# A change to a kernel

A Trainium2 kernel in raw Bass. Each change is traced through the code before it is run; then its result is given, and at the end why.

## The inputs

From the reference program:

~~~python
D_MODEL = 1024
BATCH = 1
SEQ = 512
DEPTH = 1
N_HEADS = 8
HEAD_DIM = 128
ATTN_WIDTH = N_HEADS * HEAD_DIM
ROPE_THETA = 10000.0
IDX_HEADS = 8
IDX_DIM = 64
IDX_TOPK_MAX = 256
Q_BLOCK = 32
SGU_GROUPS = 8
SGU_WIDTH = 1024
SGU_GROUP_DIM = SGU_WIDTH // SGU_GROUPS
CHUNK = 128
N_GROUPS = 4
EXPERTS_PER_GROUP = 8
N_EXPERTS = N_GROUPS * EXPERTS_PER_GROUP
TOP_K_INNER = 2
D_EXPERT = 256
NORM_EPS = 1e-6
SPLIT_SIZES = (ATTN_WIDTH, ATTN_WIDTH, ATTN_WIDTH,
               IDX_HEADS * IDX_DIM, IDX_DIM, IDX_HEADS,
               SGU_WIDTH, SGU_WIDTH,
               D_MODEL, D_MODEL)
D_IN_PROJ = sum(SPLIT_SIZES)
N_META = 16
BLOCK = 128
LEAD_PAD = BLOCK - N_META
SB_HEAD_DIM = 64
SB_WIDTH = D_MODEL // 2
SB_HEADS = SB_WIDTH // SB_HEAD_DIM
HG_HEAD_DIM = 128
HG_WIDTH = D_MODEL - SB_WIDTH
HG_HEADS = HG_WIDTH // HG_HEAD_DIM
MIX_WIDTH = SB_WIDTH + HG_WIDTH
IN_SPLITS = [SB_WIDTH, SB_WIDTH, SB_WIDTH, HG_WIDTH, HG_WIDTH, HG_WIDTH, HG_WIDTH]
EPS = 1e-6
def setup_inputs(seed=0):
    out = dict(first_inputs(seed))
    for name, value in second_inputs(seed + 1).items():
        if name != "x":
            out[name + "_2"] = value
    return out
def setup_inputs(seed=0):
    import zlib
    import numpy as np
    out = dict(_drawn_inputs(seed))
    spreads = {}
    factors = {'sgu_norm_g': 3.725,
     'b_router_group': 2.747,
     'sb_gain_2': 10.021,
     'hg_gain_2': 17.275,
     'b_router_group_2': 14.6,
     'b_router_expert_2': 24.56,
     'g_final_2': 7.452,
     'b_router_expert': 6.842,
     'g_ffn_2': 5.787}
    for name, (base, spread) in spreads.items():
        noise = np.random.default_rng([zlib.crc32(name.encode()), seed]).standard_normal(out[name].shape)
        drawn = base * np.exp(spread * noise) if base else spread * noise
        out[name] = __import__('jax').numpy.asarray(drawn.astype(out[name].dtype))
    for name, factor in factors.items():
        out[name] = (out[name] * factor).astype(out[name].dtype)
    return out
~~~

## The kernel

This version passes the check below. Parts that the changes do not touch are left out, as marked.

~~~python
import concourse.bass as bass
from concourse import mybir
from contextlib import ExitStack
import numpy as np
F32 = mybir.dt.float32
F32R = mybir.dt.float32r
I32 = mybir.dt.int32
U32 = mybir.dt.uint32
ALU = mybir.AluOpType
ACT = mybir.ActivationFunctionType
AX = mybir.AxisListType
P = 128
D = 1024
SEQ = 512
NT = SEQ // P
KC = D // P
# ... lines 17 to 24 left out
EPS = 1e-6
NEG = -1.0e30
TAKEN = -3.0e38
NT2 = NT + 1
# ... lines 29 to 34 left out
RING = 3
TILE = 4096
HALF_TILE = TILE // 2
CONST_COLS = {}
def constant_table():
    parts = []
# ... lines 41 to 46 left out
    row, col = i[:, None], i[None, :]
# ... lines 48 to 69 left out
    return np.ascontiguousarray(np.concatenate(parts, axis=1).astype(np.float32))
# ... lines 71 to 73 left out
        self.index, self.reader = {}, []
    def add(self, key, reader):
        assert key not in self.index, key
        self.index[key] = len(self.reader)
        self.reader.append(reader)
# ... lines 79 to 100 left out
STREAM1 = (["qi", "sv0", "sv1", "su0", "su1", "ga0", "ga1", "wa0", "wa1", "q0", "q1", "k0", "k1", "v0", "v1",
            "gb0", "gb1", "wb0", "wb1", "wo0", "wo1"])
STREAM2 = ["sbq", "sbk", "sbv", "hi", "hq", "hg", "hf", "wo2_0", "wo2_1"]
PAIRS = NE // 2
def first_block_units():
# ... lines 106 to 152 left out
    for m in range(KC):
        u.add(("wb", m), "dve")
# ... lines 155 to 162 stand in the diff
    return u
FIRST_T = [max(s, 1) - 1 for s in range(NT2)]
STICK_W = [SEQ - P * f for f in FIRST_T]
STICK_AT = [sum(STICK_W[:s]) for s in range(NT2)]
STICK = sum(STICK_W)
def second_block_units():
# ... lines 169 to 176 stand in the diff
        u.add(("sbk", m), "act")
    u.add("sbk_meta", "act")
    for t in range(NT2):
# ... lines 180 to 209 left out
    for k in range(KC):
        u.add(("mT", k), "dve")
# ... lines 212 to 219 stand in the diff
    return u
def build(nc, x_in, pos_in, consts_in, g1_in, stream_a, kiwi_in, sgug_in, sguw_in, sgub_in, g2_in, wr_in, br_in,
          we_in, we_out, meta_in_dram, lb_in, gmix_in, stream_b, sbg_in, hgg_in, gffn_in, wr2_in, br2_in,
          wg2_in, wu2_in, wd2_in, gfin_in, gf_in, out, upto=99):
    ctx = ExitStack()
    with ctx:
        def sb(name, shape, dt=F32):
            return ctx.enter_context(nc.sbuf_tensor(name, shape, dt))
        def sem(name):
            return ctx.enter_context(nc.semaphore(name))
        def dram(name, shape, dt=F32):
            return nc.dram_tensor(name, shape, dt, kind="Internal").ap()
        bank = [ctx.enter_context(nc.psum_tensor(f"bank{i}", [P, 512], F32)) for i in range(BANKS)]
# ... lines 233 to 241 left out
        ring, ring_place = zip(*[sb_and_place(f"ring{i}", [P, TILE]) for i in range(RING)])
        arena, arena_place = sb_and_place("arena", [P, 7 * TILE])
        misc, misc_place = sb_and_place("misc", [P, 4096])
        def c(name, rows=P):
            a, b = CONST_COLS[name]
            return cst[0:rows, a:b]
        def at(base, start, shape, dt=F32):
            size = int(np.prod(shape))
            v = base[:, start:start + size]
            if dt is not F32:
                v = v.bitcast(dt)
            if len(shape) == 2:
                v = v.rearrange("p (a b) -> p a b", b=shape[1])
            if len(shape) == 3:
                v = v.rearrange("p (a b c) -> p a b c", b=shape[1], c=shape[2])
            return v
        def big(n, shape):
            return at(arena, n * TILE, shape)
        xnT = big(0, [KC, SEQ])
# ... lines 261 to 300 left out
        ssq = sb("ssq", [P, 16])
        rstd = sb("rstd", [P, 48])
# ... lines 303 to 322 left out
        weights = [sem(f"weights{i}") for i in range(RING)]
        weights_split = sem("weights_split")
        half_used = sem("half_used")
        kiwi_split = sem("kiwi_split")
# ... lines 327 to 334 stand in the diff
        var_ready = sem("var_ready"); vn_ready = sem("vn_ready")
        vn_scaled = sem("vn_scaled")
# ... lines 337 to 349 left out
        routed = sem("routed"); router_in = sem("router_in"); exp_in = sem("exp_in"); exp_out = sem("exp_out")
# ... lines 351 to 414 left out
        moes = [Moe(0, 2, 4), Moe(1, 4, 2)]
# ... lines 416 to 519 left out
        def moe_act(act, m):
# ... lines 521 to 524 left out
            with act.Fori(0, NE // STEPS) as it:
                for j in range(STEPS):
# ... lines 527 to 531 left out
                    nc.scalar.copy(m.y[0:SLOTS, q, 0:512], bank[6][0:SLOTS, :]).then_inc(m.y_free_act, 1)
# ... lines 533 to 537 left out
            with act.Fori(0, OVER) as v:
                with act.If(v < n_over):
# ... lines 540 to 542 left out
                    act.wait_ge(m.over_y, v * 2 + 1)
# ... lines 544 to 550 stand in the diff
                V.tensor_tensor(m.actT[:, q, 0:m.F, :].rearrange("p f s -> p (f s)"), m.sg[:, q, 0:w],
                                bank[4 + q][:, 0:w], ALU.mult).then_inc(ready, 1)
            def tokens(e, q):
                dve.wait_ge(m.tr_done, e)
                V.tensor_copy(m.xgT[:, q, :, :].rearrange("p k s -> p (k s)"), bank[q][:, :])\
                    .then_inc(m.xgT_ready, 1)
            def experts(it, is_last):
                for j in range(STEPS):
                    q = j % 2
                    dve.wait_ge(m.h_done, it * (2 * STEPS) + (2 * j + 2))
                    dve.wait_ge(m.sg_ready, it * STEPS + (j + 1))
                    hidden(q, m.act_ready)
                    if not (is_last and j == STEPS - 1):
                        tokens(it * STEPS + (STEPS + j + 2), 1 - q)
                    dve.wait_ge(m.y_done, it * (2 * STEPS) + (2 * j + 2))
                    dve.wait_ge(m.y_stored[q], it * (8 * STEPS) + 16 * (j // 2 + 1))
                    V.tensor_copy(m.y[0:SLOTS, q, 512:1024], bank[7][0:SLOTS, :]).then_inc(m.y_free_dve, 1)
            tokens(STEPS + 1, 0)
            with dve.Fori(0, NE // STEPS - 1) as it:
                experts(it, False)
            experts(NE // STEPS - 1, True)
            n_over = dve.value_load(m.over[0:1, 0:1], min_val=0, max_val=OVER)
            with dve.Fori(0, OVER) as v:
                with dve.If(v < n_over):
                    dve.wait_ge(m.y_stored[0], 8 * NE + 16)
                    dve.wait_ge(m.over_tr, v + 1)
                    V.tensor_copy(m.xgT[:, 0, :, :].rearrange("p k s -> p (k s)"), bank[0][:, :])\
                        .then_inc(m.over_xgT, 1)
                    dve.wait_ge(m.over_h, v * 2 + 2)
                    dve.wait_ge(m.over_sg, v + 1)
                    hidden(0, m.over_act)
                    dve.wait_ge(m.over_y, v * 2 + 2)
                    V.tensor_copy(m.y[0:SLOTS, 0, 512:1024], bank[7][0:SLOTS, :]).then_inc(m.over_y_dve, 1)
                    dve.wait_ge(m.over_stored, v * 16 + 16)
                    alone(dve)
            for n in range(2 * NT):
                k, t = n % 2, n // 2
                dve.wait_ge(gather_in[n % 4], 16 * (n // 4 + 1) + 32 * m.b)
                if k == 1:
# ... lines 590 to 596 stand in the diff
            with pool.Fori(0, NE // STEPS) as it:
                for j in range(STEPS):
                    pool.wait_ge(m.tr_done, it * STEPS + (j + 1))
                    G.tensor_copy(m.index[:, j:j + 1], m.table[:, bass.ds(it * STEPS + j, 1)])\
                        .then_inc(m.index_copied, 1)
                    pool.wait_ge(m.index_copied, it * STEPS + (j + 1))
                    alone(pool)
                    G.indirect_dma_start(m.xg[0:SLOTS, j, :], None, m.xn_rows[:, :],
                                         bass.IndirectOffsetOnAxis(ap=m.index[:, j:j + 1], axis=0))\
                        .then_inc(xg_in[j], 16)
            pool.wait_ge(routed, 2 * m.b + 2)
            pool.wait_ge(m.table_cleared, 16)
# ... lines 609 to 614 stand in the diff
                with pool.If(v < n_over):
                    pool.wait_ge(m.tr_done, NE + STEPS)
                    pool.dma_start(m.index[:, 0:1], m.slot_token[bass.ds(v * SLOTS + NE * SLOTS, SLOTS), :])\
                        .then_inc(m.over_in, 16)
                    pool.wait_ge(m.over_in, v * 32 + 16)
                    alone(pool)
                    G.indirect_dma_start(m.xg[0:SLOTS, 0, :], None, m.xn_rows[:, :],
                                         bass.IndirectOffsetOnAxis(ap=m.index[:, 0:1], axis=0))\
                        .then_inc(m.over_in, 16)
                    pool.wait_ge(m.over_stored, v * 16 + 16)
                    alone(pool)
            for q in range(2):
                pool.wait_ge(m.y_stored[q], 8 * NE + 16)
            for n in range(2 * NT):
                k, t = n % 2, n // 2
                if n >= 4:
                    pool.wait_ge(m.moe_added, n - 3)
# ... lines 632 to 668 stand in the diff
            chosen = at(arena, 3 * TILE + 3584, [NT, NE])
            for t in range(NT):
                for s in range(t + 1):
                    last = nc.tensor.matmul(r[:, t * NE:(t + 1) * NE], c("tri_lt") if s == t else c("ones"),
                                            chosen[:, s, :], start=(s == 0), stop=(s == t))
            for s in range(NT):
                last = nc.tensor.matmul(r[:, NT * NE:(NT + 1) * NE], c("ones"), chosen[:, s, :],
                                        start=(s == 0), stop=(s == NT - 1))
            end(last)
            r = begin("slots")
            pe.wait_ge(exp_in, 3 * m.b + 3)
            for n in range(2 * NT):
# ... lines 681 to 687 stand in the diff
            nc.scalar.activation(m.ework[1], m.ework[1], ACT.Exp).then_inc(exp_out, 1)
        for m in moes:
            m.in_slot = at(arena, 3 * TILE, [2 * NT, SLOTS])
            m.tagged = at(arena, 3 * TILE + 2 * NT * SLOTS, [2 * NT, NE])
            m.ework = (at(arena, 3 * TILE + 3400, [NT, NG]), at(arena, 3 * TILE + 3416, [NT]))
        def router_dve(dve, m, unit, read, then, wait_read):
            V = nc.vector
            at3 = [3 * TILE + 2 * NT * (SLOTS + NE)]
            def tmp(*shape):
                v = at(arena, at3[0], list(shape))
# ... lines 698 to 710 stand in the diff
            read(V.tensor_tensor(logits, b[:, 0:NT * w].rearrange("p (t w) -> p t w", w=w),
                                 m.br[:, None, :].broadcast_to([P, NT, w]), ALU.add))
            wait_read(dve, "router")
# ... lines 714 to 726 left out
            V.tensor_tensor(m.ework[0], gl, bc(gbest, NG), ALU.subtract).then_inc(exp_in, 1)
# ... lines 728 to 799 left out
        block2_in = sem("block2_in")
        meta_cleared = sem("meta_cleared"); meta_in = sem("meta_in")
        x_normed = sem("x_normed")
# ... lines 803 to 810 left out
        result = sem("result")
        high_ready = sem("high_ready")
        base2 = 5376
# ... lines 814 to 820 stand in the diff
        sbk = at(arena, base2 + 7168, [4, L2])
        hq = at(arena, base2 + 9728, [HGH, SEQ])
        hk = at(arena, base2 + 11776, [HGH, L2])
        bc = at(arena, base2 + 14336, [HGH, L2])
# ... lines 825 to 834 left out
        squares = at(arena, 0, [NT, D])
        sb_gain = at(misc, 0, [512]); hg_gain = at(misc, 512, [512])
# ... lines 837 to 844 stand in the diff
            if name in ("sbk", "hf"):
                return name + "_meta"
            if name in ("sbv", "hi"):
                return (name, NT2 - 1)
            return (name, NT - 1) if name == "hg" else ("wo2", int(name[-1]), NT - 1)
        def wait_read2(eng, key):
            who, reads = U2.read_count(key)
            eng.wait_ge(read_by2[who], reads)
        block = ctx.enter_context(nc.Block())
        def wait_read(eng, key):
            who, reads = U.read_count(key)
            eng.wait_ge(read_by[who], reads)
# ... lines 857 to 862 left out
        def _(sp):
# ... lines 864 to 869 left out
            sp.dma_start(sgu_b[:, :, :], sgub_in[None, :, :].broadcast_to([P, GROUPS, P])).then_inc(sgu_in, 16)
# ... lines 871 to 878 left out
            for n in range(2 * len(STREAM1)):
                if n >= RING:
# ... lines 881 to 883 left out
                    else:
                        sp.wait_ge(psum_filled, U.filled(last_unit(STREAM1[old // 2])))
                sp.dma_start(ring_raw[n % RING], stream_a[n // 2, :, (n % 2) * HALF_TILE:(n % 2 + 1) * HALF_TILE])\
                    .then_inc(weights[n % RING], 16)
# ... lines 888 to 896 left out
            sp.wait_ge(psum_filled, U.filled(("wo", 1, NT - 1)))
# ... lines 898 to 900 left out
            sp.wait_ge(routed, 2 * m.b + 2)
# ... lines 902 to 908 stand in the diff
            sp.wait_ge(m.y_done, 2 * NE)
            first = 2 * len(STREAM1)
            for n in range(first, first + 2 * len(STREAM2)):
                old = n - RING
                if n == first + RING:
                    for t in range(NT):
                        sp.wait_ge(x_normed, t + 1)
# ... lines 916 to 925 left out
                half = slice((n % 2) * HALF_TILE, (n % 2 + 1) * HALF_TILE)
                sp.dma_start(ring_raw[n % RING], stream_b[(n - first) // 2, :, half]).then_inc(weights[n % RING], 16)
# ... lines 928 to 944 left out
        def _(pe):
            def begin(key, w=512):
                who, reads = U.read_before(key)
                if who:
                    pe.wait_ge(read_by[who], reads)
                return bank[U.bank(key)]
            def end(ins):
                ins.then_inc(psum_filled, 1)
            def transposes(key, sources):
                b = begin(key)
                for j, s in enumerate(sources):
                    last = nc.tensor.transpose(b[:, j * P:(j + 1) * P], s, c("ident"))
                end(last)
# ... lines 958 to 1044 left out
            for h in range(HEADS + 1):
# ... lines 1046 to 1050 left out
                if h >= 1:
# ... lines 1052 to 1059 left out
                    for s in range(NT):
                        last = nc.tensor.matmul(b[:, s * P:SEQ], v_rows[:, s, g * HD:(g + 1) * HD],
# ... lines 1062 to 1085 left out
            def transposes2(key, sources):
                b = begin2(key)
                for j, s in enumerate(sources):
                    last_ = nc.tensor.transpose(b[:, j * P:(j + 1) * P], s, c("ident"))
                end2(last_)
# ... lines 1091 to 1100 left out
            def columns2(name, meta_too):
                pieces = [((name, m_), 0, 512) for m_ in range(4)]
                if meta_too:
                    pieces += [(name + "_meta", m_ * P, (m_ + 1) * P) for m_ in range(4)]
                tile_product(len(STREAM1) + n_stream2[name], pieces,
# ... lines 1106 to 1117 stand in the diff
            rows2("hi", hT_parts, hT_meta)
            columns2("hq", False)
            rows2("hg", hT_parts)
            columns2("hf", True)
            for h in range(SBH + 2):
                if h < SBH:
                    half = slice(SBD * (h % 2), SBD * (h % 2) + SBD)
# ... lines 1125 to 1128 left out
                if 1 <= h <= SBH:
                    g = h - 1
                    pe.wait_ge(sp_ready, h)
                    for s in range(NT2):
                        b = begin2(("R", g, s))
                        for s2 in range(s, NT2):
                            col = (FIRST_T[s2] - FIRST_T[s]) * P
# ... lines 1136 to 1199 left out
        def _(act):
            def unit(key):
                act.wait_ge(psum_filled, U.filled(key))
                return bank[U.bank(key)]
            def read(ins):
                ins.then_inc(read_by["act"], 1)
# ... lines 1206 to 1243 left out
            for n in range(4):
                dst = qT if n < 2 else kT
# ... lines 1246 to 1254 left out
            for h in range(HEADS):
                for t in range(NT):
                    act.wait_ge(logits_ready, h + 1)
                    p = probs[h % 2][:, CAUSAL_AT[t]:CAUSAL_AT[t + 1]]
                    nc.scalar.activation(p, p, ACT.Exp, bias=nm[:, h, t:t + 1], scale=HD ** -0.5,
                                         accum_out=sums[:, h, t:t + 1]).then_inc(exp_ready, 1)
# ... lines 1261 to 1267 left out
                read(nc.scalar.copy(yT[:, h, :], b[:, :]))
            for m in range(KC):
                b = unit(("gb", m))
# ... lines 1271 to 1297 stand in the diff
                act.wait_ge(psum_filled2, U2.filled(key))
# ... lines 1299 to 1304 stand in the diff
            for m_ in range(4):
                b = unit2(("sbk", m_))
                read2(A.copy(sbk[:, m_, P:L2], b[:, :]))
# ... lines 1308 to 1324 left out
            bv = b[:, :].rearrange("p (m q) -> p m q", q=P)
# ... lines 1326 to 1353 left out
            def head_exps(h):
# ... lines 1355 to 1360 left out
                A.activation(qexp[:, h % 2, :], bc[:, h, P:L2], ACT.Exp).then_inc(q_exp, 1)
# ... lines 1362 to 1380 left out
            for k in range(KC):
                b = unit2(("mT", k))
# ... lines 1383 to 1398 stand in the diff
                dve.wait_ge(psum_filled, U.filled(key))
                return bank[U.bank(key)]
            def read(ins):
                ins.then_inc(read_by["dve"], 1)
            def then(ins):
# ... lines 1404 to 1409 stand in the diff
                    n = n_split
                    dve.wait_ge(weights[n % RING], 16 * (n // RING + 1))
                    hi, lo = (v.rearrange("p k c -> p (k c)") for v in ring_parts[n % RING])
                    then(V.tensor_copy(hi, ring_raw[n % RING]))
                    V.tensor_tensor(lo, ring_raw[n % RING], hi.bitcast(F32), ALU.subtract).then_inc(weights_split, 1)
                    n_split += 1
# ... lines 1416 to 1443 left out
            hi, lo = (v.rearrange("p k c -> p (k c)") for v in kiwi_parts)
# ... lines 1445 to 1447 left out
            def rope_unit(key, t, heads, width):
# ... lines 1449 to 1453 left out
                shape = [P, 2 * heads, width // 2]
                src = b[:, :].rearrange("p (a f) -> p a f", f=width // 2)
                for table, dst in ((cos, rot_a), (sin, rot_b)):
                    row = table[:, t, 0:HD // 2:step][:, None, :].broadcast_to(shape)
                    last = V.tensor_tensor(dst[:, rotations % 2, :].rearrange("p (a f) -> p a f", f=width // 2),
# ... lines 1459 to 1524 left out
            for g in range(GROUPS):
                b = unit(("mix", g))
                m = sgu_mixed[:, g % 2, :]
                ins = V.tensor_tensor(m.rearrange("p (t q) -> p t q", q=P), b[:, :].rearrange("p (t q) -> p t q", q=P),
# ... lines 1529 to 1576 left out
            for m in range(KC):
# ... lines 1578 to 1581 left out
                ins = V.tensor_tensor(gbT[:, m, :], gbT[:, m, :], b[:, :], ALU.mult)
# ... lines 1583 to 1586 left out
                V.tensor_tensor(g_parts[1][:, m, :], gT[:, m, :], g_parts[0][:, m, :].bitcast(F32), ALU.subtract)\
# ... lines 1588 to 1605 stand in the diff
            def unit2(key):
                dve.wait_ge(psum_filled2, U2.filled(key))
# ... lines 1608 to 1628 stand in the diff
            then(V.reciprocal(lbm[:, :], lbm[:, :]))
# ... lines 1630 to 1642 left out
            scale = SBD ** -0.5
            dve.wait_ge(stored, 16 * NT)
            for h in range(SBH + 1):
                if h < SBH:
# ... lines 1647 to 1649 left out
                    for s in range(NT2):
# ... lines 1651 to 1654 left out
                        else:
                            ins = V.scalar_tensor_tensor(zs[:, 0:P], b[:, 0:P], scale, c("strict"), ALU.mult, ALU.add)
# ... lines 1657 to 1697 left out
            def level_read(n):
# ... lines 1699 to 1709 left out
                if lv == 2:
# ... lines 1711 to 1713 left out
                    for t in range(1, NT):
                        ins = V.scalar_tensor_tensor(st[:, t, :], st[:, t - 1, :], chunk_decay[:, h, t:t + 1],
# ... lines 1716 to 1750 left out
            dve.wait_ge(rms, ROOTS_BEFORE["heads"] + 1)
            for t in range(NT):
                for lo, wd, r0 in ((0, SBD, 8 * t), (512, HD, 32 + 4 * t)):
                    n_ = 512 // wd
                    v = mixed[:, t, lo:lo + 512].rearrange("p (h d) -> p h d", d=wd)
                    ins = V.tensor_tensor(v, v, rstd[:, r0:r0 + n_][:, :, None].broadcast_to([P, n_, wd]), ALU.mult)
                    if lo == 512:
                        then(ins)
                        ins = V.tensor_tensor(mixed[:, t, 512:], mixed[:, t, 512:], hgate[:, t, :], ALU.mult)
# ... lines 1760 to 1783 stand in the diff
                link("pool", pool, pool_step, ins)
            G = nc.gpsimd
            G.memset(no_token[:, :], 0).then_inc(ids_ready, 1)
            G.memset(zeros, 0.0).then_inc(ids_ready, 1)
            G.iota(token_id[:, :], pattern=[[P, NT]], base=0, channel_multiplier=1).then_inc(ids_ready, 1)
            pool.wait_ge(consts_in_s, 16)
            pool.wait_ge(sumsq, NT)
            then(G.tensor_scalar(rstd[:, 0:4], ssq[:, 0:4], 1.0 / D, EPS, ALU.mult, ALU.add))
            G.tensor_tensor(rstd[:, 0:4], rstd[:, 0:4], c("nhalf")[:, 0:4], ALU.pow).then_inc(rms, 1)
            rotations = 0
            def add_halves(key, slot, heads, width):
# ... lines 1795 to 1805 left out
                G.tensor_tensor(o[:, :, 1, :], a[:, :, 1, :], s[:, :, 0, :], ALU.add).then_inc(rotated, 1)
# ... lines 1807 to 1811 left out
            G.tensor_tensor(rstd[:, 4:8], rstd[:, 4:8], c("nhalf")[:, 0:4], ALU.pow).then_inc(rms, 1)
            pool.wait_ge(sgu_in, 48)
            for t in range(NT):
                pool.wait_ge(vn_ready, t + 1)
                G.tensor_tensor(vn[:, t, :], vn[:, t, :], sgu_g[:, :], ALU.mult).then_inc(vn_scaled, 1)
            for n in range(4):
                for t in range(NT):
# ... lines 1819 to 1843 stand in the diff
    def a(name):
        return np.asarray(inputs[name])
# ... lines 1846 to 1850 left out
    def column(v):
        return v.reshape(-1, P).T
# ... lines 1853 to 1855 left out
    parts, start = {}, 0
    for name, width in widths:
        parts[name] = w_in[:, start:start + width]
# ... lines 1859 to 1870 left out
    arrays = {
# ... lines 1872 to 1881 left out
        "router": chunks(np.concatenate([a("w_router_group")[0], a("w_router_expert")[0]], axis=1)),
        "router_b": np.concatenate([a("b_router_group"), a("b_router_expert")], axis=1),
        "expert_in": experts(a("w_expert_in")[0]),
# ... lines 1885 to 1891 stand in the diff
        "ffn_norm": a("g_ffn_2"),
# ... lines 1893 to 1908 left out
~~~

## The check

Each version is built for the chip and then run in the instruction-level simulator with its race detector on. The run must end, and the outputs must be finite and agree with the reference within bounds. A version can fail by a data race, a semaphore race, a deadlock, NaN or inf, wrong values, a read of memory that it has not written, or a refusal by the build. The simulator fills memory that was never written with NaN and refuses most reads of bytes that still belong to an earlier tile. The race detector takes semaphore waits and drains, with what follows from them, as order. Queue order serves between TensorE's matmuls and transposes, except in the row-tile case below; on another engine it does not order a compute instruction's write after an earlier compute instruction's read, whatever the distance. It also counts as data races, when nothing orders them, two engines on one PSUM bank and 32-partition quadrant, reads included; two matmuls from different row tiles of one tiling mode into one bank and quadrant; and two Pool instructions in which different Q7 cores both read or both write the same 16 partitions, the cores being counted from each operand's start partition. A wait on an engine's compute instruction covers its earlier compute instructions. Most reads of SBUF or PSUM bytes last written under another tensor's name are refused, padding included.

## Change 1, to the kernel above

~~~diff
--- before.py
+++ after.py
@@ -155,8 +155,9 @@
     for n in range(2):
         for t in range(NT):
             u.add(("wo", n, t), "dve")
-    for k in range(KC):
-        u.add(("x2T", k), "dve")
+    for t in range(NT):
+        for half in range(2):
+            u.add(("x2T", t, half), "act")
     u.add("router", "dve")
     u.add("ranks", "dve")
     u.add("slots", "dve")
@@ -169,8 +170,9 @@
     u = Units()
     for n in range(2):
         u.add(("metaT", n), "dve")
-    for k in range(KC):
-        u.add(("hT", k), "dve")
+    for t in range(NT):
+        for half in range(2):
+            u.add(("hT", t, half), "dve")
     for m in range(4):
         u.add(("sbq", m), "act")
     for m in range(4):
@@ -212,8 +214,9 @@
     for n in range(2):
         for t in range(NT):
             u.add(("wo2", n, t), "dve")
-    for k in range(KC):
-        u.add(("x2T", k), "dve")
+    for t in range(NT):
+        for half in range(2):
+            u.add(("x2T", t, half), "act")
     u.add("router", "dve")
     u.add("ranks", "dve")
     u.add("slots", "dve")
@@ -327,8 +330,10 @@
         consts_in_s = sem("consts_in"); x_in_s = sem("x_in_s"); small_in = sem("small_in"); sgu_in = sem("sgu_in")
         dve_step = sem("dve_step"); act_step = sem("act_step"); pool_step = sem("pool_step")
         sumsq = sem("sumsq"); rms = sem("rms"); scaled = sem("scaled")
-        TILES_BEFORE = {"in": 0, "moe0": 4, "out1": 8, "in2": 12, "moe1": 17, "out2": 21}
-        ROOTS_BEFORE = {"in": 0, "sgu": 1, "moe0": 2, "out1": 3, "in2": 4, "heads": 5, "moe1": 6, "out2": 7}
+        TILES_BEFORE = {"in": 0, "moe0": 4, "between": 8, "moe1": 17, "out2": 21}
+        ROOTS_BEFORE = {"in": 0, "sgu": 1, "moe0": 2, "between": 6, "heads": 15, "moe1": 16, "out2": 20}
+        BETWEEN = ["meta", "out0", "out1", "in0", "out2", "in1", "out3", "in2", "in3"]
+        BETWEEN_COLUMN = {"meta": 4, **{f"out{t}": t for t in range(NT)}, **{f"in{t}": 5 + t for t in range(NT)}}
         angles_ready = sem("angles_ready"); trig_ready = sem("trig_ready")
         rotated = sem("rotated");
         rel_used = sem("rel_used")
@@ -544,7 +549,7 @@
                     nc.scalar.copy(m.y[0:SLOTS, 0, 0:512], bank[6][0:SLOTS, :]).then_inc(m.over_y_act, 1)
                     act.wait_ge(m.over_stored, v * 16 + 16)
                     alone(act)
-        def moe_dve(dve, m, then):
+        def moe_dve(dve, m, after):
             V, w = nc.vector, m.F * SLOTS
             dve.sem_inc(m.y_free_dve, 1)
             def hidden(q, ready):
@@ -590,7 +595,9 @@
                     dve.wait_ge(m.moe_added, n)
                 V.scalar_tensor_tensor(x[:, t, :], m.gathered[:, n % 4, :], m.gates[:, k, t:t + 1], x[:, t, :],
                                        ALU.mult, ALU.add).then_inc(m.moe_added, 1)
-        def moe_pool(pool, m):
+                if k == 1:
+                    after(t)
+        def moe_pool(pool, m, before_overflow, after_gather):
             G = nc.gpsimd
             pool.wait_ge(routed, 2 * m.b + 1)
             pool.wait_ge(m.rows_stored, 16 * NT)
@@ -609,6 +616,7 @@
             for n in range(2 * NT):
                 G.indirect_dma_start(m.slot_token[:, :], bass.IndirectOffsetOnAxis(ap=m.slot_at[:, n:n + 1], axis=0),
                                      token_id[:, n % NT:n % NT + 1], None).then_inc(m.slots_written, 16)
+            before_overflow()
             pool.wait_ge(m.slots_written, 16 * 2 * NT)
             n_over = pool.value_load(m.over[0:1, 0:1], min_val=0, max_val=OVER)
             with pool.Fori(0, OVER) as v:
@@ -632,37 +640,47 @@
                 G.indirect_dma_start(m.gathered[:, n % 4, :], None, m.y_rows[:, :],
                                      bass.IndirectOffsetOnAxis(ap=m.row_at[:, k * NT + t:k * NT + t + 1], axis=0))\
                     .then_inc(gather_in[n % 4], 16)
+                after_gather(n)
         def norm_act(act, m, ready):
             for t in range(NT):
                 ready(act, t)
                 nc.scalar.activation(m.rows[:, t, :], x[:, t, :], ACT.Square, accum_out=ssq[:, t:t + 1])\
                     .then_inc(sumsq, 1)
-            act.wait_ge(rms, m.roots + 1)
-            act.wait_ge(sumsq, m.tiles + NT)
-            for t in range(NT):
-                nc.scalar.activation(m.rows[:, t, :], x[:, t, :], ACT.Copy, scale=rstd[:, t:t + 1])\
-                    .then_inc(scaled, 1)
+        def inverse_rms(pool, column, squares, then):
+            G, v = nc.gpsimd, rstd[:, column:column + 1]
+            pool.wait_ge(sumsq, squares)
+            then(G.tensor_scalar(v, ssq[:, column:column + 1], 1.0 / D, EPS, ALU.mult, ALU.add))
+            G.tensor_tensor(v, v, c("nhalf")[:, 0:1], ALU.pow).then_inc(rms, 1)
         def norm_pool(pool, m, then):
-            G = nc.gpsimd
-            pool.wait_ge(sumsq, m.tiles + NT)
-            then(G.tensor_scalar(rstd[:, 0:NT], ssq[:, 0:NT], 1.0 / D, EPS, ALU.mult, ALU.add))
-            G.tensor_tensor(rstd[:, 0:NT], rstd[:, 0:NT], c("nhalf")[:, 0:NT], ALU.pow).then_inc(rms, 1)
+            for t in range(NT):
+                inverse_rms(pool, t, m.tiles + t + 1, then)
+        def norm_dve(dve, m, t):
+            if t == 0:
+                dve.wait_ge(router_in, 48 * m.b + 48)
+            dve.wait_ge(rms, m.roots + t + 1)
+            nc.vector.scalar_tensor_tensor(m.rows[:, t, :], x[:, t, :], rstd[:, t:t + 1], m.gain, ALU.mult, ALU.mult)\
+                .then_inc(m.normed, 1)
         def router_sp(sp, m):
             for t in range(NT):
                 sp.wait_ge(m.normed, t + 1)
                 sp.dma_start(m.xn_rows[t * P:(t + 1) * P, :], m.rows[:, t, :]).then_inc(m.rows_stored, 16)
         def router_pe(pe, m, U, begin, end, transposes, wait_read):
-            pe.wait_ge(m.normed, NT)
-            for k in range(KC):
-                transposes(("x2T", k), [m.rows[:, t, k * P:(k + 1) * P] for t in range(NT)])
-            pe.wait_ge(router_in, 48 * m.b + 48)
-            wait_read(pe, ("x2T", KC - 1))
-            r = begin("router")
             w = NG + NE
-            for t in range(NT):
-                for k in range(KC):
-                    last = nc.tensor.matmul(r[:, t * w:(t + 1) * w], m.xnT[:, k, t * P:(t + 1) * P], m.wr[:, k, :],
-                                            start=(k == 0), stop=(k == KC - 1))
+            for t in range(NT + 1):
+                if t < NT:
+                    pe.wait_ge(m.normed, t + 1)
+                    for half in range(2):
+                        transposes(("x2T", t, half), [m.rows[:, t, k * P:(k + 1) * P]
+                                                      for k in range(4 * half, 4 * half + 4)])
+                if t == 1:
+                    wait_read(pe, ("x2T", 0, 1))
+                    r = begin("router")
+                if t >= 1:
+                    s = t - 1
+                    wait_read(pe, ("x2T", s, 1))
+                    for k in range(KC):
+                        last = nc.tensor.matmul(r[:, s * w:(s + 1) * w], m.xnT[:, k, s * P:(s + 1) * P], m.wr[:, k, :],
+                                                start=(k == 0), stop=(k == KC - 1))
             end(last)
             pe.wait_ge(exp_in, 3 * m.b + 2)
             r = begin("ranks")
@@ -681,7 +699,12 @@
                 last = nc.tensor.matmul(r[0:SLOTS, 0:NE], m.in_slot[:, n, :], m.tagged[:, n, :],
                                         start=(n == 0), stop=(n == 2 * NT - 1))
             end(last)
-        def router_act(act, m):
+        def router_act(act, m, unit, read):
+            for t in range(NT):
+                for half in range(2):
+                    b = unit(("x2T", t, half))
+                    read(nc.scalar.copy(m.xnT[:, 4 * half:4 * half + 4, t * P:(t + 1) * P],
+                                        b[:, :].rearrange("p (k q) -> p k q", q=P)))
             act.wait_ge(exp_in, 3 * m.b + 1)
             nc.scalar.activation(m.ework[0], m.ework[0], ACT.Exp).then_inc(exp_out, 1)
             act.wait_ge(exp_in, 3 * m.b + 2)
@@ -698,13 +721,6 @@
                 at3[0] += int(np.prod(shape))
                 assert at3[0] <= 3 * TILE + 3400
                 return v
-            dve.wait_ge(router_in, 48 * m.b + 48)
-            for t in range(NT):
-                dve.wait_ge(scaled, m.tiles + t + 1)
-                V.tensor_tensor(m.rows[:, t, :], m.rows[:, t, :], m.gain, ALU.mult).then_inc(m.normed, 1)
-            for k in range(KC):
-                b = unit(("x2T", k))
-                read(V.tensor_copy(m.xnT[:, k, :], b[:, :]))
             w = NG + NE
             logits = tmp(NT, w)
             b = unit("router")
@@ -814,7 +830,7 @@
         hT_parts = (part("hT_high", arena_place, 0, [KC, SEQ]), part("hT_low", arena_place, base2 + 18944, [KC, SEQ]))
         hT_meta = (part("hT_meta_high", arena_place, TILE, [KC, P]), part("hT_meta_low", misc_place, 3072, [KC, P]))
         resid_rows = dram("resid_rows", [SEQ, D])
-        xs2 = at(arena, base2, [NT2, D])
+        xs2 = at(arena, 18944, [NT2, D])
         hv = at(arena, base2, [NT2, HGH * HD])
         sbv = at(arena, base2 + 2560, [NT2, SBH * SBD])
         sbq = at(arena, base2 + 5120, [4, SEQ])
@@ -837,8 +853,14 @@
         gf = at(misc, 1024, [D])
         meta = at(misc, 2048, [D])
         chunk_decay = sb("chunk_decay", [P, HGH, NT2])
-        gmix = sb("gmix", [P, KC])
+        gmix = at(arena, 3 * TILE + 3072, [D])
         lbl = sb("lbl", [P, 2, HGH]); lb = sb("lb", [P, HGH]); oml = sb("oml", [P, HGH]); lbm = sb("lbm", [P, HGH])
+        def norm_pieces2():
+            for n in range(2):
+                yield ("metaT", n), [v[:, 4 * n:4 * n + 4, :] for v in hT_meta]
+            for t in range(NT):
+                for n in range(2):
+                    yield ("hT", t, n), [v[:, 4 * n:4 * n + 4, t * P:(t + 1) * P] for v in hT_parts]
         def last_unit2(name):
             if name in ("sbq", "hq"):
                 return (name, 3)
@@ -902,7 +924,7 @@
             sp.dma_start(sb_gain, sbg_in.broadcast_to([P, 512])).then_inc(block2_in, 16)
             sp.dma_start(hg_gain, hgg_in.broadcast_to([P, 512])).then_inc(block2_in, 16)
             sp.dma_start(gf, gf_in.broadcast_to([P, D])).then_inc(block2_in, 16)
-            sp.dma_start(gmix[:, :], gmix_in).then_inc(block2_in, 16)
+            sp.dma_start(gmix, gmix_in.broadcast_to([P, D])).then_inc(block2_in, 16)
             sp.dma_start(lbl[:, :, :], lb_in.rearrange("p (r h) -> p r h", r=2)).then_inc(block2_in, 16)
             sp.wait_ge(meta_cleared, 1)
             sp.dma_start(meta[P - META:P, :], meta_in_dram).then_inc(meta_in, 16)
@@ -1106,12 +1128,15 @@
                              lambda w, part, i, k: [v[:, k, i % 4 * P:(i % 4 + 1) * P] for v in w],
                              lambda w, part, i, k: [v[:, 4 * part + k, :] for v in (hT_parts if i < 4 else hT_meta)],
                              begin2, end2)
-            pe.wait_ge(scaled, TILES_BEFORE["in2"] + NT2)
+            pe.wait_ge(scaled, NT + 1)
             for n in range(2):
                 transposes2(("metaT", n), [xs2[:, 0, (4 * n + j) * P:(4 * n + j + 1) * P] for j in range(4)])
-            for k in range(KC):
-                transposes2(("hT", k), [xs2[:, 1 + t, k * P:(k + 1) * P] for t in range(NT)])
-            wait_read2(pe, ("hT", KC - 1))
+            for t in range(NT):
+                pe.wait_ge(scaled, NT + 1 + t + 1)
+                for half in range(2):
+                    transposes2(("hT", t, half), [xs2[:, 1 + t, k * P:(k + 1) * P]
+                                                  for k in range(4 * half, 4 * half + 4)])
+            wait_read2(pe, ("hT", NT - 1, 1))
             columns2("sbq", False)
             columns2("sbk", True)
             rows2("sbv", hT_parts, hT_meta)
@@ -1271,27 +1296,24 @@
                 read(nc.scalar.activation(gbT[:, m, :], b[:, :], ACT.Sigmoid))
             m = moes[0]
             norm_act(act, m, lambda e, t: wait_read(e, ("wo", 1, t)))
-            router_act(act, m)
+            router_act(act, m, unit, read)
             moe_act(act, m)
-            def squares_of(t):
-                return at(arena, 3 * TILE + t * D, [D])
+            def squares_of(n):
+                return at(arena, 4 * TILE + (n % 2) * D, [D])
             A = nc.scalar
-            for t in range(NT):
-                act.wait_ge(m.moe_added, 2 * t + 2)
-                A.activation(squares_of(t), x[:, t, :], ACT.Square, accum_out=ssq[:, t:t + 1]).then_inc(sumsq, 1)
-            act.wait_ge(rms, ROOTS_BEFORE["out1"] + 1)
-            act.wait_ge(sumsq, TILES_BEFORE["out1"] + NT)
-            for t in range(NT):
-                A.activation(x[:, t, :], x[:, t, :], ACT.Copy, scale=rstd[:, t:t + 1]).then_inc(scaled, 1)
-            act.wait_ge(meta_in, 16)
-            A.activation(squares_of(0), meta, ACT.Square, accum_out=ssq[:, 4:5]).then_inc(sumsq, 1)
-            for t in range(NT):
-                act.wait_ge(x_normed, t + 1)
-                A.activation(squares_of(1 + t), x[:, t, :], ACT.Square, accum_out=ssq[:, 5 + t:6 + t]).then_inc(sumsq, 1)
-            act.wait_ge(rms, ROOTS_BEFORE["in2"] + 1)
-            A.activation(xs2[:, 0, :], meta, ACT.Copy, scale=rstd[:, 4:5]).then_inc(scaled, 1)
-            for t in range(NT):
-                A.activation(xs2[:, 1 + t, :], x[:, t, :], ACT.Copy, scale=rstd[:, 5 + t:6 + t]).then_inc(scaled, 1)
+            for n, what in enumerate(BETWEEN):
+                t, col = (0 if what == "meta" else int(what[-1])), BETWEEN_COLUMN[what]
+                if what == "meta":
+                    act.wait_ge(meta_in, 16)
+                    act.wait_ge(m.moe_added, 1)
+                elif what[:-1] == "out":
+                    act.wait_ge(m.moe_added, 2 * t + 2)
+                else:
+                    act.wait_ge(x_normed, t + 1)
+                if n >= 2:
+                    act.wait_ge(sumsq, TILES_BEFORE["between"] + n - 1)
+                A.activation(squares_of(n), meta if what == "meta" else x[:, t, :], ACT.Square,
+                             accum_out=ssq[:, col:col + 1]).then_inc(sumsq, 1)
             act.wait_ge(lb_out, 1)
             A.activation(lbl[:, :, :], lbl[:, :, :], ACT.Exp).then_inc(lb_exp, 1)
             def unit2(key):
@@ -1299,6 +1321,9 @@
                 return bank[U2.bank(key)]
             def read2(ins):
                 ins.then_inc(read_by2["act"], 1)
+            for key, parts in norm_pieces2():
+                b = unit2(key)
+                A.copy(parts[0], b[:, :].rearrange("p (k q) -> p k q", q=P)).then_inc(high_ready, 1)
             for m_ in range(4):
                 b = unit2(("sbq", m_))
                 read2(A.copy(sbq[:, m_, :], b[:, :]))
@@ -1383,16 +1408,13 @@
                 A.copy(mixed_parts[0][:, k, :], b[:, :]).then_inc(high_ready, 1)
             m = moes[1]
             norm_act(act, m, lambda e, t: wait_read2(e, ("wo2", 1, t)))
-            router_act(act, m)
+            router_act(act, m, unit2, read2)
             moe_act(act, m)
             for t in range(NT):
                 act.wait_ge(m.moe_added, 2 * t + 2)
-                A.activation(squares_of(t), x[:, t, :], ACT.Square, accum_out=ssq[:, t:t + 1])\
-                    .then_inc(sumsq, 1)
-            act.wait_ge(rms, ROOTS_BEFORE["out2"] + 1)
-            act.wait_ge(sumsq, TILES_BEFORE["out2"] + NT)
-            for t in range(NT):
-                A.activation(x[:, t, :], x[:, t, :], ACT.Copy, scale=rstd[:, t:t + 1]).then_inc(scaled, 1)
+                if t >= 2:
+                    act.wait_ge(sumsq, TILES_BEFORE["out2"] + t - 1)
+                A.activation(squares_of(t), x[:, t, :], ACT.Square, accum_out=ssq[:, t:t + 1]).then_inc(sumsq, 1)
         @block.vector
         def _(dve):
             def unit(key):
@@ -1404,6 +1426,15 @@
                 link("dve", dve, dve_step, ins)
             V = nc.vector
             n_split = 0
+            def residual_and_norm(dve, m, name, unit, read):
+                for n in range(2):
+                    for t in range(NT):
+                        b = unit((name, n, t))
+                        xv = x[:, t, n * 512:(n + 1) * 512]
+                        read(V.tensor_tensor(xv, xv, b[:, :], ALU.add))
+                        if n == 1 and t >= 1:
+                            norm_dve(dve, m, t - 1)
+                norm_dve(dve, m, NT - 1)
             def split_weights(upto):
                 nonlocal n_split
                 while n_split < upto:
@@ -1588,18 +1619,24 @@
                     .then_inc(merged, 1)
             split_weights(2 * len(STREAM1))
             dve.wait_ge(x_in_s, 32)
-            for n in range(2):
-                for t in range(NT):
-                    b = unit(("wo", n, t))
-                    xv = x[:, t, n * 512:(n + 1) * 512]
-                    read(V.tensor_tensor(xv, xv, b[:, :], ALU.add))
+            residual_and_norm(dve, moes[0], "wo", unit, read)
             m = moes[0]
             router_dve(dve, m, unit, read, then, wait_read)
-            moe_dve(dve, m, then)
-            dve.wait_ge(block2_in, 16 * 5)
-            for t in range(NT):
-                dve.wait_ge(scaled, TILES_BEFORE["out1"] + t + 1)
-                V.tensor_tensor(x[:, t, :], x[:, t, :], gf, ALU.mult).then_inc(x_normed, 1)
+            def normed_by(what, gain, dst, src, ready):
+                col = BETWEEN_COLUMN[what]
+                dve.wait_ge(rms, ROOTS_BEFORE["between"] + BETWEEN.index(what) + 1)
+                V.scalar_tensor_tensor(dst, src, rstd[:, col:col + 1], gain, ALU.mult, ALU.mult).then_inc(ready, 1)
+            def between(t):
+                if t == 0:
+                    dve.wait_ge(block2_in, 16 * 5)
+                    normed_by("meta", gmix, xs2[:, 0, :], meta, scaled)
+                if 1 <= t <= NT:
+                    normed_by(f"out{t - 1}", gf, x[:, t - 1, :], x[:, t - 1, :], x_normed)
+                if 2 <= t:
+                    normed_by(f"in{t - 2}", gmix, xs2[:, t - 1, :], x[:, t - 2, :], scaled)
+            moe_dve(dve, m, between)
+            between(NT)
+            between(NT + 1)
             then(V.tensor_tensor(lbm[:, :], lbl[:, 0, :], lbl[:, 1, :], ALU.max))
             V.tensor_tensor(lbl[:, :, :], lbl[:, :, :], lbm[:, None, :].broadcast_to([P, 2, HGH]), ALU.subtract)\
                 .then_inc(lb_out, 1)
@@ -1608,21 +1645,13 @@
                 return bank[U2.bank(key)]
             def read2(ins):
                 ins.then_inc(read_by2["dve"], 1)
-            split_weights(2 * len(STREAM1) + 1)
-            for n in range(2):
-                b = unit2(("metaT", n))
-                gm = gmix[:, 4 * n:4 * n + 4][:, :, None].broadcast_to([P, 4, P])
-                bv = b[:, :].rearrange("p (k q) -> p k q", q=P)
-                hi, lo = (v[:, 4 * n:4 * n + 4, :] for v in hT_meta)
-                tmp = at(ring[RING - 1], HALF_TILE + n * 512, [4, P])
-                then(V.tensor_tensor(tmp, bv, gm, ALU.mult))
-                then(V.tensor_copy(hi, tmp))
-                read2(V.tensor_tensor(lo, tmp, hi.bitcast(F32), ALU.subtract))
-            for k in range(KC):
-                b = unit2(("hT", k))
-                hi, lo = (v[:, k, :] for v in hT_parts)
-                then(V.tensor_scalar(hi, b[:, :], gmix[:, k:k + 1], None, ALU.mult))
-                read2(V.scalar_tensor_tensor(lo, b[:, :], gmix[:, k:k + 1], hi.bitcast(F32), ALU.mult, ALU.subtract))
+            for i, (key, parts) in enumerate(norm_pieces2()):
+                dve.wait_ge(high_ready, i + 1)
+                b = unit2(key)
+                read2(V.tensor_tensor(parts[1], b[:, :].rearrange("p (k q) -> p k q", q=P), parts[0].bitcast(F32),
+                                      ALU.subtract))
+                if i == 1:
+                    split_weights(2 * len(STREAM1) + 1)
             split_weights(2 * len(STREAM1) + 4)
             dve.wait_ge(lb_exp, 1)
             then(V.tensor_tensor(lbm[:, :], lbl[:, 0, :], lbl[:, 1, :], ALU.add))
@@ -1760,24 +1789,24 @@
                     then(ins)
                 V.tensor_tensor(mixed[:, t, :], mixed[:, t, :], misc[:, 0:D], ALU.mult).then_inc(heads_normed, 1)
             for k in range(KC):
-                dve.wait_ge(high_ready, k + 1)
+                dve.wait_ge(high_ready, 2 + 2 * NT + k + 1)
                 b = unit2(("mT", k))
                 hi, lo = (v[:, k, :] for v in mixed_parts)
                 read2(V.tensor_tensor(lo, b[:, :], hi.bitcast(F32), ALU.subtract))
             split_weights(2 * (len(STREAM1) + len(STREAM2)))
             dve.wait_ge(x_in_s, 48)
-            for n in range(2):
-                for t in range(NT):
-                    b = unit2(("wo2", n, t))
-                    xv = x[:, t, n * 512:(n + 1) * 512]
-                    read2(V.tensor_tensor(xv, xv, b[:, :], ALU.add))
+            residual_and_norm(dve, moes[1], "wo2", unit2, read2)
             m = moes[1]
             router_dve(dve, m, unit2, read2, then, wait_read2)
-            moe_dve(dve, m, then)
-            dve.wait_ge(block2_in, 16 * 6)
-            for t in range(NT):
-                dve.wait_ge(scaled, TILES_BEFORE["out2"] + t + 1)
-                V.tensor_tensor(x[:, t, :], x[:, t, :], gf, ALU.mult).then_inc(result, 1)
+            def last_norm(t):
+                if t == 0:
+                    dve.wait_ge(block2_in, 16 * 6)
+                else:
+                    dve.wait_ge(rms, ROOTS_BEFORE["out2"] + t)
+                    V.scalar_tensor_tensor(x[:, t - 1, :], x[:, t - 1, :], rstd[:, t - 1:t], gf, ALU.mult, ALU.mult)\
+                        .then_inc(result, 1)
+            moe_dve(dve, m, last_norm)
+            last_norm(NT)
         @block.gpsimd
         def _(pool):
             def then(ins):
@@ -1819,25 +1848,21 @@
                     add_halves(("qk", n, t), t, 4, HD)
             m = moes[0]
             norm_pool(pool, m, then)
-            moe_pool(pool, m)
-            def inverse_rms(dst, n, width, ready):
-                then(G.tensor_scalar(dst, dst if n is None else n, 1.0 / width, EPS, ALU.mult, ALU.add))
-                G.tensor_tensor(dst, dst, c("nhalf")[:, 0:dst.shape[1]], ALU.pow).then_inc(ready, 1)
-            G.memset(meta, 0.0).then_inc(meta_cleared, 1)
-            pool.wait_ge(sumsq, TILES_BEFORE["out1"] + NT)
-            inverse_rms(rstd[:, 0:4], ssq[:, 0:4], D, rms)
-            pool.wait_ge(sumsq, TILES_BEFORE["in2"] + NT2)
-            pool.wait_ge(scaled, TILES_BEFORE["out1"] + NT)
-            inverse_rms(rstd[:, 4:9], ssq[:, 4:9], D, rms)
+            def between(n):
+                inverse_rms(pool, BETWEEN_COLUMN[BETWEEN[n]], TILES_BEFORE["between"] + n + 1, then)
+            moe_pool(pool, m, lambda: G.memset(meta, 0.0).then_inc(meta_cleared, 1),
+                     lambda n: between(0) if n == 5 else None)
+            for n in range(1, len(BETWEEN)):
+                between(n)
             pool.wait_ge(squares_ready, 2)
             then(G.tensor_scalar(rstd[:, 0:32], rstd[:, 0:32], 1.0 / SBD, EPS, ALU.mult, ALU.add))
             then(G.tensor_scalar(rstd[:, 32:48], rstd[:, 32:48], 1.0 / HD, EPS, ALU.mult, ALU.add))
             G.tensor_tensor(rstd[:, :], rstd[:, :], c("nhalf"), ALU.pow).then_inc(rms, 1)
             m = moes[1]
             norm_pool(pool, m, then)
-            moe_pool(pool, m)
-            pool.wait_ge(sumsq, TILES_BEFORE["out2"] + NT)
-            inverse_rms(rstd[:, 0:4], ssq[:, 0:4], D, rms)
+            moe_pool(pool, m, lambda: None, lambda n: None)
+            for t in range(NT):
+                inverse_rms(pool, t, TILES_BEFORE["out2"] + t + 1, then)
 def kernel(**inputs):
     import concourse.bacc as bacc
     from concourse.bass_utils import run_bass_kernel_spmd as run
@@ -1885,7 +1910,7 @@
         "expert_out": experts(a("w_expert_out")[0]),
         "meta": a("meta_tokens_2"),
         "lb": a("lb_logits_2").reshape(2, HGH, P).transpose(2, 0, 1).reshape(P, 2 * HGH),
-        "mix_norm": column(a("g_mix_2")[0]),
+        "mix_norm": a("g_mix_2"),
         "stream_b": np.stack([chunks(parts2[name]) for name in STREAM2]),
         "sb_gain": a("sb_gain_2"),
         "hg_gain": a("hg_gain_2"),
~~~

### Trace

1. Hunks in order.
- Units: x2T becomes (t, half), read by act; hT becomes (t, half), read by dve.
- TILES_BEFORE and ROOTS_BEFORE are rewritten, BETWEEN and its columns added.
- moe_dve calls after(t); moe_pool calls before_overflow and after_gather.
- The inverse root is per column. norm_dve makes rows in one instruction.
- router_pe interleaves; router_act copies xnT.
- xs2 moves to arena 18944, gmix to arena 15360 as [P, D].
- SP broadcasts gmix; PE waits on scaled per tile.
- ACT: squares at 16384 in two buffers, BETWEEN loop, high copies.
- DVE: residual_and_norm, between, low parts, high_ready offset, last_norm.
- Pool: early memset of meta, per-tile roots. Host: mix_norm is a row.

2. Unit order. Eight x2T units precede router as before. Could router's open bank be hit by later transposes? bank[7] is in use and a PSUM partition has eight banks, so with rotation router takes the bank of x2T(0,0). At t=1 PE waits for act's read of x2T(0,1), which covers (0,0). Units (2,0) to (3,1) lie in other banks. The allocator is left out, but begin takes its reader from it. Filled counts stay in order, since router ends last.

3. Router data. For s=0 PE waits for act's read of x2T(0,1); for s=3, that of (3,1), at t=4. act writes columns of later t meanwhile, disjoint bytes. The removed PE wait on router_in is replaced by a chain: normed 1 comes from DVE after `dve.wait_ge(router_in, 48 * m.b + 48)`. Router accumulation groups still run one after another in their bank.

4. norm_dve. Does it deadlock inside the residual loop? At n=1, t=1 it wants rms roots+1; pool wants sumsq tiles+1; act wants DVE's read of (wo,1,0), already issued. For t=3 the call follows the last read. Printed, SP waits for psum_filled of wo(1,3), and PE's banks for that depend on older units. The router_in DMAs' own gate is left out. Rows[t] holds act's square first; sumsq to rms orders the overwrite.

5. Counts. rms: in 1, sgu 1, moe0 4, between 9, heads 1, moe1 4, giving bases 2, 6, 15, 16, 20. sumsq: 4, 4, 9, 4 give 4, 8, 17, 21. All match. scaled: 4 from the first norm, then DVE adds meta (5) and in0 to in3 (6 to 9); PE waits for 5 and NT+1+t+1. Two engines increment it, but wait 5 needs all four earlier ones plus meta.

6. between, run by hand. DVE adds n=0 and n=1 (moe_added 2), then after(0) wants rms 7. Pool issues gather 5 at moe_added 2, then wants sumsq 9; act's meta square needs meta_in and moe_added 1. It proceeds. After n=3, out0 wants rms 8; pool first issues gathers 6 and 7, needing moe_added 3 and 4, which n=3 supplied. sumsq 10 needs moe_added 2. Next, after(2): out1 wants rms 9 (moe_added 4), in0 wants 10 (x_normed 1).

7. Last trips. after(3): out2 wants 11 (moe_added 6), in1 12 (x_normed 2). between(4): out3 wants 13 (moe_added 8), in2 14 (x_normed 3). between(5): in3 wants 15 (x_normed 4). No cycle. Each in-read of x written by DVE itself is ordered through x_normed, act, sumsq, pool and rms, not by queue order.

8. meta_in. The memset follows pool's routed wait and precedes its overflow waits; SP then loads meta. block2_in reaches 80 with sb, hg, gf, gmix and lbl, issued before the meta_cleared wait. DVE's wait is satisfiable.

9. Square buffers. At n the wait is sumsq 8+n-1, exactly square n-2. For the final norm, 21+t-1 is square t-2. Same-engine overwrites are ordered.

10. Arena. gmix is 15360 to 16384, squares 16384 to 18432, xs2 18944 to 24064, hT_low starts at 24320, hT_high is 0 to 4096 and hT_meta_high 4096 to 5120. None overlap. hq (15104), hk (17152) and bc (19712) overlap old gmix, squares and xs2, but are filled from units that follow PE's wait for the last hT read, hence after xs2 is transposed and in3 is normed.

11. Does gmix land on live router data? It covers ework at 15688 and chosen at 15872. SP issues it after routed 2; the increments and the gate calculation are left out. DVE's slot calculation should be behind that, but this cannot be shown. The earlier version wrote squares at 12288 during gathers, so gates are not in that scratch.

12. Do squares or xs2 hit m.gathered, live until moe_added 8? Its address is left out. Nothing printed puts it in 16384 to 24064.

13. SP once waited for meta_cleared after all of moe_pool; now it can load the first three ring halves after y_done 2*NE, before moe_pool ends. Whether overflow weights lie in the ring is left out. The remaining `sp.wait_ge(m.y_done, 2 * NE)` guards the main loop; no printed line uses the ring in overflow. This is the least covered place.

14. PE transposing metaT while others finish: scaled 5 follows pool's y_stored waits and the gather, so MoE bank readers are done. Unit 8, hT(3,0), waits for DVE's metaT(0) read, which needs no later PE work. act writes hT_high only after its BETWEEN loop, hence after moe_added 8.

15. High and low parts. DVE waits high_ready i+1 before reading the same bank, so no act and DVE bank collision arises; PE's wait for DVE's read covers act's copy. Ten pieces precede mT, matching 2+2*NT+k+1. The scratch tmp is gone. Host mix_norm is [1, D], broadcast like gf.

16. rstd and ssq reuse. out0's root overwrites rstd[0], read by norm_dve; act's square waited for moe_added 2 from DVE, so reads are covered. Columns 4 to 8 are separate from 0 to 3. last_norm(4) wants rms 24, and pool gives 20+4. The gate of the sixth block2_in DMA is left out.

17. Forecast. Counts, chains and shown ranges hold. The riskiest new access is xs2[0] written while gathers run: rms 7 orders it after the experts, and the printed ranges place nothing live there. The earlier ring load and gmix placement stay the residual risks, as hidden lines decide them. A pass is expected.

Verdict before the run: it passes the check (chance of passing: 70 in 100).

### Result

The version passed the check.

## Why change 1 passed

A near version deadlocked:

~~~text
DeadlockException: Deadlock detected!
simulate(): machine quiescent with 42 timeline(s) still parked — deadlock:
  core 0 I-10510: parked on SemWait { wait: SyncWait { sync_type: semaphore, id: 169, ant_name: Some("moe_added0"), wait_mode: sem_ge_imm, wait_value: Some(3), wait_reg: None }, receive_overhead_ns: 8 }
  core 0 I-357: parked on SemWait { wait: SyncWait { sync_type: semaphore, id: 226, ant_name: Some("x_normed"), wait_mode: sem_ge_imm, wait_value: Some(1), wait_reg: None }, receive_overhead_ns: 0 }
[cut]
~~~

From that version to this one:

~~~diff
--- before.py
+++ after.py
@@ -598,5 +598,5 @@
                 if k == 1:
                     after(t)
-        def moe_pool(pool, m, before_overflow):
+        def moe_pool(pool, m, before_overflow, after_gather):
             G = nc.gpsimd
             pool.wait_ge(routed, 2 * m.b + 1)
@@ -641,4 +641,5 @@
                                      bass.IndirectOffsetOnAxis(ap=m.row_at[:, k * NT + t:k * NT + t + 1], axis=0))\
                     .then_inc(gather_in[n % 4], 16)
+                after_gather(n)
         def norm_act(act, m, ready):
             for t in range(NT):
@@ -1848,7 +1849,10 @@
             m = moes[0]
             norm_pool(pool, m, then)
-            moe_pool(pool, m, lambda: G.memset(meta, 0.0).then_inc(meta_cleared, 1))
-            for n, what in enumerate(BETWEEN):
-                inverse_rms(pool, BETWEEN_COLUMN[what], TILES_BEFORE["between"] + n + 1, then)
+            def between(n):
+                inverse_rms(pool, BETWEEN_COLUMN[BETWEEN[n]], TILES_BEFORE["between"] + n + 1, then)
+            moe_pool(pool, m, lambda: G.memset(meta, 0.0).then_inc(meta_cleared, 1),
+                     lambda n: between(0) if n == 5 else None)
+            for n in range(1, len(BETWEEN)):
+                between(n)
             pool.wait_ge(squares_ready, 2)
             then(G.tensor_scalar(rstd[:, 0:32], rstd[:, 0:32], 1.0 / SBD, EPS, ALU.mult, ALU.add))
@@ -1857,5 +1861,5 @@
             m = moes[1]
             norm_pool(pool, m, then)
-            moe_pool(pool, m, lambda: None)
+            moe_pool(pool, m, lambda: None, lambda n: None)
             for t in range(NT):
                 inverse_rms(pool, t, TILES_BEFORE["out2"] + t + 1, then)
~~~

The easiest break was the cycle inside moe 0's gathers. After its second add, DVE enters `after(0)`, and `normed_by("meta", ...)` waits for rms 7. Pool's gather n waits for `m.moe_added` n - 3, so gather 6 needs 3 and gather 5 needs only 2.

The near version gave Pool all eight gathers before the first root. Pool then waited for moe_added 3, which DVE could give only after rms 7. The message's `moe_added0` wait with value 3 matches gather 6. The parked `x_normed` wait for 1 is likely SP's, since ACT stops earlier, at moe_added 4 for out1.

Here `lambda n: between(0) if n == 5 else None` issues the meta root right after gather 5. It needs sumsq 9, and ACT's meta square needs only `meta_in` and moe_added 1; `before_overflow` cleared meta earlier. Rms 7 then frees DVE, whose adds n = 2 and n = 3 raise moe_added to 3 and 4 before `after(1)` asks for rms 8. Gathers 6 and 7 need exactly those values, and root out0 follows them. The rule comes from the code's waits and in-order issue on each engine; the message confirms the near case.

On a chip. No chip run of this version is shown, and a pass in the simulator leaves that open.

The trace in hindsight. The forecast was right. Step 6 decided it: rms 7, sumsq 9, gather 5 at moe_added 2, then 3 and 4 from adds n = 2 and n = 3 before `after(1)`. Step 7's rms values 11 to 15 recount correctly. No step's conclusion is shown false, but the last inference of step 11 does not hold as reasoned: the old square that reached 15360 to 16384 was that of t = 3, written only after moe_added 8, when the gates had been read, so it says nothing about gates in gmix's range. Step 2 leaned on the left-out allocator, and steps 4, 11, 12, 13 and 16 on left-out gates or addresses: router_in's gate, gmix over router scratch, `m.gathered`, the ring load before moe_pool ends, and the sixth block2_in DMA. The pass settles these for the simulated inputs only; an overflow on other inputs is not run. Step 17 named the xs2 write as riskiest, though the gather cycle closed in step 6 was the nearer danger.

To carry over. When norms are moved into a gather loop with four slots, check that the engine issuing the gathers also issues the root the consumer waits for before its first gather that needs the consumer's next add.
